# A change to a kernel

A Trainium2 kernel in raw Bass. Each change is traced through the code before it is run; then its result is given, and at the end why.

## The inputs

From the reference program:

~~~python
D_MODEL = 1024
BATCH = 1
SEQ = 512
DEPTH = 2
N_META = 16
POOL_WIDTH = D_MODEL // 2
POOL_WINDOWS = (2, 4, 8, 16)
POOL_GROUPS = len(POOL_WINDOWS)
POOL_GROUP_DIM = POOL_WIDTH // POOL_GROUPS
N_HEADS = 8
QK_NOPE_DIM = 64
QK_ROPE_DIM = 32
QK_HEAD_DIM = QK_NOPE_DIM + QK_ROPE_DIM
V_HEAD_DIM = 64
MLA_WIDTH = N_HEADS * V_HEAD_DIM
KV_LORA_RANK = 256
Q_LORA_RANK = 768
ROPE_THETA = 10000.0
NORM_EPS = 1e-6
Q_BLOCK = 128
MASK_VALUE = -1e30
IN_SPLITS = (POOL_WIDTH, POOL_WIDTH, Q_LORA_RANK, KV_LORA_RANK, QK_ROPE_DIM, MLA_WIDTH, D_MODEL, D_MODEL)
D_IN = sum(IN_SPLITS)
IN_SPLIT_POINTS = tuple(int(v) for v in np.cumsum(IN_SPLITS)[:-1])
DEPTH_2 = 1
N_ATTN_HEADS = 8
SUB_HEAD_DIM = 64
V_HEAD_DIM_2 = 2 * SUB_HEAD_DIM
ATTN_WIDTH = N_ATTN_HEADS * V_HEAD_DIM_2
LAMBDA_BASE = 0.8
LAMBDA_AMP = 0.6
LAMBDA_RATE = 0.3
LRU_WIDTH = 1024
LRU_BLOCKS = 8
LRU_BLOCK_DIM = LRU_WIDTH // LRU_BLOCKS
CONV_WIDTH = 4
CONV_PAD_LEFT = (CONV_WIDTH - 1) // 2
LRU_C = 8.0
def setup_inputs(seed=0):
    out = dict(first_inputs(seed))
    for name, value in second_inputs(seed + 1).items():
        if name != "x":
            out[name + "_2"] = value
    return out
def setup_inputs(seed=0):
    import zlib
    import numpy as np
    out = dict(_drawn_inputs(seed))
    spreads = {}
    factors = {'norm_gain': 3.384,
     'pool_scale': 7.432,
     'q_a_norm_gain': 8.0,
     'kv_a_norm_gain': 8.0,
     'q_norm_gain': 8.0,
     'k_norm_gain': 8.0,
     'b_gates_2': 47.126,
     'q_norm_gain_2': 24.272,
     'k_norm_gain_2': 12.934,
     'attn_subln_gain_2': 109.695,
     'lru_ba_2': 200.0,
     'lru_bi_2': 200.0,
     'norm2_gain_2': 9.779,
     'b_group_router_2': 34.634,
     'b_expert_router_2': 44.8,
     'norm1_gain_2': 3.254,
     'lambda_q1_2': 6.163,
     'lambda_k1_2': 5.797,
     'lambda_k2_2': 5.626,
     'conv_w_2': 27.728,
     'conv_b_2': 64.0,
     'lru_wa_2': 45.512,
     'lru_wi_2': 43.408,
     'lru_lambda_2': 41.824,
     'w_lru_o_2': 8.0}
    for name, (base, spread) in spreads.items():
        noise = np.random.default_rng([zlib.crc32(name.encode()), seed]).standard_normal(out[name].shape)
        drawn = base * np.exp(spread * noise) if base else spread * noise
        out[name] = __import__('jax').numpy.asarray(drawn.astype(out[name].dtype))
    for name, factor in factors.items():
        out[name] = (out[name] * factor).astype(out[name].dtype)
    return out
~~~

## The kernel

This version passes the check below. Parts that the changes do not touch are left out, as marked.

~~~python
import math
from contextlib import ExitStack
import numpy as np
import concourse.bass as bass
from concourse import mybir
from concourse.alu_op_type import AluOpType as ALU
F32 = mybir.dt.float32
I32 = mybir.dt.int32
F32R = mybir.dt.float32r
U32 = mybir.dt.uint32
ACT = mybir.ActivationFunctionType
AX = mybir.AxisListType
P = 128
D = 1024
DC = D // P
SEQ = 512
META = 16
T = META + SEQ
HALF = T // 2
LAYERS = 2
HEADS = 8
NOPE, ROPE, VD = 64, 32, 64
QK = NOPE + ROPE
QR, KVR = 768, 256
QC, KC = QR // P, KVR // P
POOLW = 512
PG = POOLW // P
# ... lines 28 to 33 left out
C_U, C_Z, C_Q, C_ROPE, C_ZM, C_GP, C_GM = 0, 512, 1024, 2048, 2080, 2592, 3616
R_L, R_A, R_B, R_R, R_S, R_X, R_M, R_W, R_P, R_Q, R_WT, R_END = (
# ... lines 36 to 41 left out
LOW = 2 * SLOT_F
ACCS = 4
# ... lines 44 to 56 left out
S = SEQ
QT = S // P
# ... lines 59 to 103 left out
class Counts:
# ... lines 105 to 107 left out
        self.slots = {}
        self.inside = None
        self.layer, self.before = None, {}
    def mark(self, sem, label=None, by=1):
        if self.layer == 0:
            self.before.setdefault(sem.name, self.value.get(sem.name, 0))
        self.value[sem.name] = self.value.get(sem.name, 0) + by
        if label is not None:
            assert (sem.name, label, self.layer) not in self.marks, label
# ... lines 117 to 136 left out
    def at(self, sem, label, back=0):
        if self.known is None:
            return 1
        marks = self.known.marks
        if self.layer is not None and back and self.layer == 0:
            return self.known.before[sem.name]
        if self.layer is not None and (sem.name, label, self.layer) in marks:
            return marks[sem.name, label, self.layer - back][1]
        key = (sem.name, label, None)
        loop, v = marks[key if key in marks else (sem.name, label, LAYERS - 1)]
        return self._value(sem.name, loop, v, back)
# ... lines 148 to 150 left out
        slots = self.known.slots
        return next(slots[label, x] for x in (self.layer, None, LAYERS - 1) if (label, x) in slots)
# ... lines 153 to 156 left out
def program(nc, a, out, known=None, debug=None):
    n = Counts(known)
    mark, at, now = n.mark, n.at, n.now
    with ExitStack() as ctx:
# ... lines 161 to 168 left out
        ring, ring_split = sb_split("ring", [P, LOW + DC * T])
# ... lines 170 to 176 left out
        qk, qk_split = sb_split("qk", [P, 2 * HEADS, T])
# ... lines 178 to 232 left out
        vflat = v_split[:, :, :].rearrange("p c t -> p (c t)")
        cn_up, cn_low = [work_split[:, c, :] for c in range(QC + KC)], [latent_split[:, c, :] for c in range(QC + KC)]
        flat_of = lambda x: x[:, :, :].rearrange("p c t -> p (c t)")
# ... lines 236 to 251 left out
        h2_low = [ring_split[:, LOW + c * T:LOW + c * T + S] for c in range(DC)]
        h2_up = [h_split[:, c, 0:S] for c in range(DC)]
# ... lines 254 to 258 left out
        q2, k2 = qk[:, 0:DC, 0:S], qk[:, DC:, 0:S]
        workf = work[:, :, :].rearrange("p c t -> p (c t)")
        v2 = workf[:, 0:QT * D].rearrange("p (j n) -> p j n", j=QT)
        merged = work[:, :, 0:S]
        lru_x = latent
        gelu = [zp[:, c, 0:S] if c < PG else o[:, c - PG, 0:S] for c in range(DC)]
        tmp = [v[:, i, :] for i in range(NT)]
        probs2 = [[gate[:, c, 0:S] for c in range(2)], [krope[:, c, 0:S] for c in range(2)],
                  [v[:, c, :] for c in range(2)]]
        padf = upad[:, :, :].rearrange("p c t -> p (c t)")
        probsT2 = [padf[:, i * S:(i + 1) * S].rearrange("p (j q) -> p j q", j=QT) for i in range(4)]
# ... lines 270 to 297 left out
        R = o[:, :, :].rearrange("p c t -> p (c t)")
        rot2 = const[:, K_ROT2:K_ROT2 + P]
        blocks = const[:, K_BD:K_BD + P]
        acc = ctx.enter_context(nc.psum_tensor("acc", [P, ACCS, 2, 512], F32))
        psum_filled = sem("psum_filled")
        act_evacuated = sem("act_evacuated")
        dve_evacuated = sem("dve_evacuated")
        act_made = sem("act_made")
        dve_made = sem("dve_made")
        pool_made = sem("pool_made")
# ... lines 308 to 341 left out
        def layer_granules(layer):
# ... lines 343 to 345 left out
            gp, gm = cut("gp", w, C_GP, 256, 4), cut("gm", w, C_GM, 256, 4)
# ... lines 347 to 392 left out
        for over in ("+",):
            shapes1["gate" + over], shapes1["up" + over] = (0, DC, HID), (1, DC, HID)
            shapes1["down" + over] = (2, HID // P, D)
        background = ([("z", i) for i in range(PG)] + [("pg", i) for i in range(PG)]
                      + [x for m in range(DC) for x in (("gp", m), ("yp", m))])
        items_of = [[(hd, i) for hd in range(HEADS) for i in tiles_of(l)] for l in range(LAYERS)]
        def background_at(step, steps):
            lo, hi = -(-step * len(background) // steps), -(-(step + 1) * len(background) // steps)
            return background[lo:hi]
        def gate_uses():
            order = []
            for x in background:
                if x[0] in ("z", "gp"):
                    order.append(x)
            order += [("zm", c) for c in range(PG)] + [("gm", m) for m in range(DC)]
            return {x: i for i, x in enumerate(order)}, order
        gate_no, gate_order = gate_uses()
        def gate_reader(x):
            return {"z": ("zs", x[1]), "gp": ("yp", x[1]), "zm": ("og", x[1]), "gm": ("mg", x[1])}[x[0]]
# ... lines 412 to 419 stand in the diff
            return tiles[3 * (u % 4):3 * (u % 4) + 3]
        JOBS_A = ([(("c", j), f"cq{j // 2}", j % 2) for j in range(QC + KC)]
                  + [(("u", j), f"u{j // 2}", j % 2) for j in range(PG)] + [(("rope", 0), "rope", 0)])
        JOBS_B = ([(("z", j), f"z{j // 2}", j % 2) for j in range(PG)]
                  + [x for m in range(DC) for x in ((("gp", m), f"gp{m // 2}", m % 2), (("yp", m), f"pup{m // 4}", m % 4))])
        JOBS_C = ([(("zm", j), f"zm{j // 2}", j % 2) for j in range(PG)]
                  + [x for m in range(DC) for x in ((("gm", m), f"gm{m // 2}", m % 2), (("ym", m), f"mup{m // 4}", m % 4))]
                  + [(("out", m), f"wo{m // 2}", m % 2) for m in range(DC)])
# ... lines 428 to 438 stand in the diff
                  + [(("v2w", g, j), f"v{g}", j) for g in range(4) for j in range(2)]
                  + [(("lx", c), f"lx{c // 2}", c % 2) for c in range(DC)]
                  + [(("lg", c), f"lg{c // 2}", c % 2) for c in range(DC)]
# ... lines 442 to 444 left out
        job_no2 = {x[0]: i for i, x in enumerate(JOBS_2)}
        EARLY2 = job_no2["lg", 0]
        up2 = [x[:, :, :].rearrange("p c t -> p (c t)")[:, i * D:(i + 1) * D].rearrange("p (k m) -> p k m", k=DC)
               for x in (o_split, zp_split) for i in range(2)]
        up2_late = [x[:, :, :].rearrange("p c t -> p (c t)")[:, 0:D].rearrange("p (k m) -> p k m", k=DC)
                    for x in (trig_split, krope_split)]
        def weight2_up(i):
            return up2[i % 4] if i < EARLY2 else up2_late[i % 2]
        def wide_up(i):
            x = (o_split, zp_split)[i // 2 % 2][:, :, :].rearrange("p c t -> p (c t)")[:, 0:2 * D]
            return x.rearrange("p (j k m) -> p j k m", j=2, k=DC)
        def columns2(name, j, of=ring):
            return weight2(name, of)[:, :, j * P:(j + 1) * P]
        LOW_BY_POOL = [job_no2["lx", c] for c in range(4, DC)]
# ... lines 459 to 480 left out
        def _(sp):
# ... lines 482 to 484 left out
            sp.wait_ge(pool_made, at(pool_made, "vrows"))
# ... lines 486 to 494 left out
            def load_granule(i, name, src):
                slot = PLACE1[i]
                before = [x for x, place in zip(LAST1[:i], PLACE1) if place == slot]
                if before or n.layer:
                    last = before[-1] if before else [x for x, place in zip(LAST1, PLACE1) if place == slot][-1]
                    sp.wait_ge(psum_filled, at(psum_filled, spent_in(last), back=not before))
# ... lines 501 to 557 left out
            for name in GRANULES2:
# ... lines 559 to 561 left out
                else:
                    last = [x for x, place in zip(LAST1, PLACE1) if place == slot][-1]
                    sp.wait_ge(psum_filled, at(psum_filled, spent_in(last)))
# ... lines 565 to 576 left out
                if name == "q0":
                    sp.wait_ge(dve_made, at(dve_made, ("tok", "kv", NT - 1)))
                    sp.dma_start(trig[:, :, 0:S], a["rotary"]).then_inc(const_loaded, 16)
# ... lines 580 to 618 left out
            if debug is not None:
# ... lines 620 to 623 left out
        def _(pe):
            jobs = []
            def released(before, by, layer):
                here, n.layer = n.layer, layer
                pe.wait_ge(by, at(by, before))
                n.layer = here
# ... lines 630 to 644 stand in the diff
            def loaded(name):
                slot = shapes1[name][0]
                pe.wait_ge(w1_loaded[slot], at(w1_loaded[slot], name))
            def product(label, reader, lhs, rhs, rows_=P, at_row=0, before=None):
                dst = accumulator(label, reader)
                for k, w in enumerate(lhs):
                    if before:
                        before(k)
                    for half in range(2):
                        ins = nc.tensor.matmul(dst[at_row:at_row + rows_, half, 0:HALF], w,
                                               rhs(k)[:, half * HALF:(half + 1) * HALF],
                                               start=(k == 0), stop=(k == len(lhs) - 1),
                                               skip_group_check=True)
                done(ins, label)
            def product_split(label, reader, up, low, before=None):
                jobs_, j = job_no[label]
                _, name, column = jobs_[j]
                dst = accumulator(label, reader)
                by = pool_made if jobs_ is JOBS_B else dve_made
                pe.wait_ge(by, at(by, ("wlow",) + label))
                w1, w0 = weight_up(jobs_, j), columns(name, column, ring_split)
                last, rows_ = w1.shape[1] - 1, w1.shape[2]
                for k in range(last + 1):
                    if before:
                        before(k)
                    for half in range(2):
                        c = slice(half * HALF, (half + 1) * HALF)
                        for i, (w, x) in enumerate(((w1, up[k]), (w1, low[k]), (w0, up[k]))):
                            ins = nc.tensor.matmul(dst[0:rows_, half, 0:HALF], w[:, k, :], x[:, c],
                                                   start=(k == 0 and i == 0), stop=(k == last and i == 2),
                                                   skip_group_check=True)
                done(ins, label)
            def first_products():
                dst = [accumulator(("c", c), act_evacuated) for c in range(2)]
                for k in range(DC):
                    pe.wait_ge(dve_made, at(dve_made, ("hlow", k)))
                    for c in range(2):
                        if k == 0:
                            pe.wait_ge(dve_made, at(dve_made, ("wlow", "c", c)))
                        w1, w0 = weight_up(JOBS_A, c), columns("cq0", c, ring_split)
                        for half in range(2):
                            t = slice(half * HALF, (half + 1) * HALF)
                            for i, (w, x) in enumerate(((w1, h_up[k]), (w1, h_low[k]), (w0, h_up[k]))):
                                ins = nc.tensor.matmul(dst[c][:, half, 0:HALF], w[:, k, :], x[:, t],
                                                       start=(k == 0 and i == 0), stop=(k == DC - 1 and i == 2),
                                                       skip_group_check=True)
# ... lines 691 to 697 left out
            pe.wait_ge(pool_made, at(pool_made, "vrows"))
# ... lines 699 to 719 left out
            pe.wait_ge(pool_made, at(pool_made, "ones"))
            for n.layer in range(LAYERS):
                items, units = items_of[n.layer], units_of[n.layer]
                STEPS, UNITS = len(items) + 3, len(units)
                chunk = lambda x: (lambda k: x[:, k, :])
                first_products()
                for c in range(2, QC + KC):
                    product_split(("c", c), act_evacuated, h_up, h_low)
                    if c == 2:
                        product("ss_h", act_evacuated, [ones[:, :]], lambda k: sum_sq,
                                before=lambda k: pe.wait_ge(square_sum, at(square_sum, "sum", back=1)))
                for j in range(PG):
                    product_split(("u", j), dve_evacuated, h_up, h_low)
                    if j == 0:
                        pe.wait_ge(pool_made, at(pool_made, "ckv_sum"))
# ... lines 735 to 737 left out
                def unit(j):
# ... lines 739 to 742 left out
                    if kind == "kv" and i == 0:
                        pe.wait_ge(dve_made, at(dve_made, ("wlow", "kvb")))
                    for k in range(count):
# ... lines 746 to 748 left out
                        if kind == "q":
                            if begins and k % 2 == 0:
                                pe.wait_ge(pool_made, at(pool_made, ("wlow", "qb", k // 2)))
                            w1 = q_up[k // 2][:, k % 2 * 2 * width:(k % 2 + 1) * 2 * width]
                            w0 = weight(f"qb{k // 2}", ring_split)[:, k % 2, :]
                        else:
                            w1, w0 = kv_up[:, k * D:(k + 1) * D], weight("kvb", ring_split)[:, k, :]
                        up, low = cn_up[first + k][:, t0:t0 + nt], cn_low[first + k][:, t0:t0 + nt]
                        for half in range(2):
                            c = slice(half * width, (half + 1) * width)
                            for part, (x, w) in enumerate(((up, w1), (low, w1), (up, w0))):
                                ins = nc.tensor.matmul(dst[0:nt, half, 0:width], x, w[:, c],
                                                       start=(k == 0 and part == 0), stop=(k == count - 1 and part == 2),
                                                       skip_group_check=True)
# ... lines 763 to 785 left out
                def scores(s):
                    hd, i = items[s]
# ... lines 788 to 796 left out
                def turn(s):
                    hd, i = items[s]
# ... lines 799 to 806 left out
                def values(s):
                    hd, i = items[s]
# ... lines 809 to 812 left out
                    for j in range(i + 1):
                        nk = TILES[j][1]
                        ins = nc.tensor.matmul(dst[r:r + VD, 0, 0:nt], v[0:nk, j, hd * VD:(hd + 1) * VD],
                                               probsT[s % 2][0:nk, j, 0:nt], start=(j == 0), stop=(j == i),
                                               skip_group_check=True)
                    done(ins, ("o", s))
                def back(x):
# ... lines 820 to 829 left out
                    else:
                        product_split(x, dve_evacuated, zp_up, zp_low,
                                      before=(lambda k: pe.wait_ge(pool_made, at(pool_made, ("zplow", k))))
# ... lines 833 to 863 left out
            def product3(label, reader, up, low, before=None):
                i = job_no2[label]
                _, name, j = JOBS_2[i]
                dst = accumulator(label, reader)
                by = pool_made if i in LOW_BY_POOL else dve_made
                pe.wait_ge(by, at(by, ("wlow",) + label))
                w1, w0 = weight2_up(i), columns2(name, j, ring_split)
                for k in range(DC):
                    if before:
                        before(k)
                    for i, (w, x) in enumerate(((w1, up[k]), (w1, low[k]), (w0, up[k]))):
                        ins = nc.tensor.matmul(dst[:, 0, :], w[:, k, :], x, start=(k == 0 and i == 0),
                                               stop=(k == DC - 1 and i == 2), skip_group_check=True)
                done(ins, label)
# ... lines 878 to 881 left out
            product2("ss_1", act_evacuated, [ones[:, :]], lambda k: sum_sq[:, META:T],
                     before=lambda k: pe.wait_ge(square_sum, at(square_sum, "sum")))
            def first_pair():
                dst = [accumulator(("qk", c), act_evacuated) for c in range(2)]
                for c in range(2):
                    pe.wait_ge(dve_made, at(dve_made, ("wlow", "qk", c)))
# ... lines 888 to 893 left out
                for c in range(2):
                    for k in range(DC):
                        if c == 0:
                            pe.wait_ge(pool_made, at(pool_made, ("h2low", k)))
# ... lines 898 to 916 left out
            for g in range(4):
                name = f"v{g}"
                for j in range(2):
                    pe.wait_ge(dve_made, at(dve_made, ("wlow", "v2w", g, j)))
                i = job_no2["v2w", g, 0]
                for pair in range(2):
                    dst = accumulator(("v2", g, pair), act_evacuated)
                    for side in range(2):
                        rows_ = slice((2 * pair + side) * P, (2 * pair + side + 1) * P)
                        w1, w0 = wide_up(i), weight2(name, ring_split)
                        for k in range(DC):
                            for part, (x, w) in enumerate(((h2_up, w1[:, :, k, :]), (h2_low, w1[:, :, k, :]),
                                                           (h2_up, w0[:, k, :]))):
                                ins = nc.tensor.matmul(dst[:, side, 0:WIDE], x[k][:, rows_], w,
# ... lines 931 to 941 stand in the diff
                                           start=True, stop=True)
# ... lines 943 to 949 stand in the diff
                done(ins, ("t2", s))
# ... lines 951 to 970 stand in the diff
                if c >= LAG:
                    pe.wait_ge(act_made, at(act_made, ("sqo", c - LAG)))
                    product2(("oss", c - LAG), act_evacuated, [ones[:, :]], on(tmp[(c - LAG) % 2]))
            def lru(u):
# ... lines 975 to 978 left out
                if d == 0:
                    pe.wait_ge(pool_made, at(pool_made, ("conv", c)))
                dst = accumulator(("lru", u), act_evacuated)
                for kind in range(2):
                    ins = nc.tensor.matmul(dst[:, kind, :], weight2(name)[:, 8 * kind + 4 * d + c % 4, :],
                                           lru_x[:, c, 0:S], start=True, stop=True)
                done(ins, ("lru", u))
# ... lines 986 to 1058 left out
            def three(dst, up, low, w_up_, w_low_, start, stop):
                for i, (x, w) in enumerate(((up, w_up_), (low, w_up_), (up, w_low_))):
                    ins = nc.tensor.matmul(dst, x, w, start=start and i == 0, stop=stop and i == 2,
                                           skip_group_check=True)
# ... lines 1063 to 1174 left out
        def _(act):
# ... lines 1176 to 1194 left out
            def upper(dst, src, label):
                nc.scalar.activation(dst, src, ACT.Copy).then_inc(act_made, 1)
                mark(act_made, label)
            def weights_upper(jobs_, i):
                if i < len(jobs_):
                    label, name, j = jobs_[i]
                    if name == "rope":
                        act.wait_ge(rope_loaded, at(rope_loaded, name))
# ... lines 1203 to 1216 stand in the diff
                        act.wait_ge(psum_filled, at(psum_filled, ("kv", NT - 1)))
                    upper(weight_up(jobs_, i), columns(name, j), ("wup",) + label)
            def weights2_upper(i):
                if i < len(JOBS_2):
# ... lines 1221 to 1223 left out
                    if i < 4:
                        act.wait_ge(psum_filled, at(psum_filled, ("ym" if i < 2 else "out", DC - 1)))
                    elif i == EARLY2:
                        act.wait_ge(dve_made, at(dve_made, ("qkr", 2 * DC - 1)))
                    elif i == EARLY2 + 1:
                        act.wait_ge(psum_filled, at(psum_filled, ("t2", len(items2) - 1)))
                    else:
                        act.wait_ge(psum_filled, at(psum_filled, job_done(i - (4 if i < EARLY2 else 2))))
                    upper(weight2_up(i), columns2(name, j), ("wup",) + label)
            def h_upper(c, of):
                act.wait_ge(dve_evacuated, of)
                g = LV * n.layer + c
                nc.scalar.activation(h_up[c], hres[:, c, :], ACT.Copy, scale=vecs[:, g:g + 1]).then_inc(act_made, 1)
# ... lines 1237 to 1247 left out
            for n.layer in range(LAYERS):
                items, units = items_of[n.layer], units_of[n.layer]
                STEPS, UNITS = len(items) + 3, len(units)
# ... lines 1251 to 1257 left out
                for c in range(QC + KC):
                    src = result(("c", c))
                    if c == 0:
                        act.wait_ge(square_sum, at(square_sum, "sum", back=1))
                    nc.scalar.activation(flat2(work[:, c, :]), src, ACT.Square)
                    nc.scalar.activation(flat2(latent[:, c, :]), src, ACT.Copy).then_inc(act_evacuated, 1)
# ... lines 1264 to 1345 left out
                for s in range(STEPS):
                    if s < len(items):
                        hd, i = items[s]
# ... lines 1349 to 1364 left out
                    if 2 <= s < len(items) + 2:
                        hd, i = items[s - 2]
# ... lines 1367 to 1372 left out
                        ins = nc.scalar.activation(probsT[s % 2][0:META, 0, 0:nt], src[0:META, 0, 0:nt], ACT.Copy)
                        if i:
                            ins = nc.scalar.activation(probsT[s % 2][:, 1:i + 1, 0:nt], src[:, 1:i + 1, 0:nt], ACT.Copy)
                        ins.then_inc(act_evacuated, 1)
                        mark(act_evacuated, ("t", s - 2))
                    if s >= 3:
                        hd, i = items[s - 3]
# ... lines 1380 to 1382 left out
                        r = VD * (hd % 2)
                        nc.scalar.activation(o[r:r + VD, hd // 2, t0:t0 + nt], acc[r:r + VD, slot, 0, 0:nt],
                                             ACT.Copy).then_inc(act_evacuated, 1)
                        mark(act_evacuated, ("o", s - 3))
                    for x in background_at(s, STEPS):
                        if x[0] == "pg":
                            act.wait_ge(dve_evacuated, at(dve_evacuated, x))
# ... lines 1390 to 1402 stand in the diff
                def merged_upper(m):
                    act.wait_ge(dve_made, at(dve_made, ("mg", m)))
                    upper(m_up[m], work[:, m, :], ("mup", m))
                for m in range(DC):
                    act.wait_ge(dve_evacuated, at(dve_evacuated, ("gm", m)))
# ... lines 1408 to 1422 stand in the diff
                        h_upper(m, of)
                        n.layer = here
                    squares(m, ("out", m), ("sq", m))
                    if m in (4, 5) and here + 1 < LAYERS:
                        n.layer = here + 1
                        weights_upper(JOBS_A, m - 4)
# ... lines 1429 to 1434 left out
            def result2(label):
                act.wait_ge(psum_filled, at(psum_filled, label))
                return acc[:, n.slot((label)), 0, :]
            def evacuated(ins, label):
                ins.then_inc(act_evacuated, 1)
                mark(act_evacuated, label)
# ... lines 1441 to 1468 left out
            for g in range(4):
                for pair in range(2):
                    result2(("v2", g, pair))
                    slot = n.slot(("v2", g, pair))
                    evacuated(nc.scalar.activation(v2[:, 2 * pair:2 * pair + 2, g * WIDE:(g + 1) * WIDE],
                                                   acc[:, slot, :, 0:WIDE], ACT.Copy), ("v2", g, pair))
# ... lines 1475 to 1478 left out
            for s in range(STEPS2):
                if s < len(items2):
                    act.wait_ge(psum_filled, at(psum_filled, ("s2", s)))
                    act.wait_ge(dve_made, at(dve_made, ("max2", s)))
                    if s >= 3:
                        act.wait_ge(psum_filled, at(psum_filled, ("t2", s - 3)))
                    slot = n.slot(("s2", s))
                    for c in range(2):
                        b = 2 * (s % 2) + c
                        ins = nc.scalar.activation(probs2[s % 3][c], acc[:, slot, c, :], ACT.Exp, scale=SCALE2,
# ... lines 1489 to 1495 stand in the diff
                    weights2_upper(EARLY2)
                if 2 <= s < len(items2) + 2:
                    src = result2(("t2", s - 2)).rearrange("p (j q) -> p j q", j=QT)
                    if s >= 6:
                        act.wait_ge(psum_filled, at(psum_filled, ("o2", s - 6)))
# ... lines 1501 to 1508 stand in the diff
            def output_squares(c):
                if c >= 2:
                    act.wait_ge(psum_filled, at(psum_filled, ("oss", c - 2)))
                act.wait_ge(act_evacuated, at(act_evacuated, ("o2", len(items2) - 1)))
                made(nc.scalar.activation(tmp[c % 2], q2[:, c, :], ACT.Square), ("sqo", c))
            for c in range(2):
                output_squares(c)
            for c in range(DC + LAG):
                if c < DC:
                    evacuated(nc.scalar.activation(gelu[c], result2(("lg", c)), ACT.Copy), ("lg", c))
                    weights2_upper(job_no2["lg", c] + 2)
                if c >= LAG:
# ... lines 1521 to 1523 left out
                    elif i == 0:
                        act.wait_ge(pool_made, at(pool_made, ("conv", DC - 1)))
# ... lines 1526 to 1550 left out
            def gate2(label, col, i):
# ... lines 1552 to 1554 left out
                if i == 1 or i == 0:
                    act.wait_ge(psum_filled, at(psum_filled, ("t2", len(items2) - 1)))
# ... lines 1557 to 1707 left out
        def _(dve):
# ... lines 1709 to 1721 left out
            def evacuated(ins, label):
                ins.then_inc(dve_evacuated, 1)
                mark(dve_evacuated, label)
# ... lines 1725 to 1755 left out
            def weights_lower(jobs_, i):
                if i < len(jobs_):
                    label, name, j = jobs_[i]
                    lower(columns(name, j, ring_split), columns(name, j), weight_up(jobs_, i),
                          ("wlow",) + label, ("wup",) + label)
# ... lines 1761 to 1801 left out
            for n.layer in range(LAYERS):
                items, units = items_of[n.layer], units_of[n.layer]
                STEPS, UNITS = len(items) + 3, len(units)
# ... lines 1805 to 1861 left out
                def mixed(g):
                    w = 2 ** (g + 1)
                    dve.wait_ge(pool_made, at(pool_made, ("window", g)))
# ... lines 1865 to 1883 left out
                def unit_normed(j):
# ... lines 1885 to 1891 left out
                    part = y[:, :, NOPE:]
# ... lines 1893 to 1951 left out
                def normalise(s):
                    hd, i = items[s]
# ... lines 1954 to 1959 left out
                for s in range(STEPS):
                    if s < len(items):
                        hd, i = items[s]
# ... lines 1963 to 1969 left out
                        chain(nc.vector.tensor_reduce(top, src[:, 0:t0 + nt], AX.X, ALU.max))
                        made(ts(top, top, -SCALE1, None, ALU.mult), ("max", s))
                    if 1 <= s <= len(items):
# ... lines 1973 to 1979 stand in the diff
                    g = gate[:, gate_no["zm", c] % 2, :]
                    chain(stt(out=g, in0=g, scalar=1.0, in1=krope[:, c % 2, :], op0=ALU.add, op1=ALU.mult))
                    if c == 0:
                        dve.wait_ge(act_evacuated, at(act_evacuated, ("o", len(items) - 1)))
                        if n.layer == LAYERS - 1:
                            dve.wait_ge(pool_made, at(pool_made, "no_meta"))
                    made(nc.vector.tensor_tensor(o[:, c, :], o[:, c, :], g, ALU.mult), ("og", c))
                for c in range(PG):
                    src = result(("zm", c))
                    if c >= 2:
                        dve.wait_ge(dve_made, at(dve_made, ("og", c - 2)))
                    evacuated(nc.vector.tensor_tensor(flat2(krope[:, c % 2, :]), src, flat2(inv[:, :]), ALU.mult),
# ... lines 1992 to 1998 stand in the diff
                def merged_lower(m):
                    lower(m_low[m], work[:, m, :], m_up[m], ("mlow", m), ("mup", m))
                for m in range(DC):
# ... lines 2002 to 2008 stand in the diff
                    dve.wait_ge(act_made, at(act_made, ("tanh", "gm", m)))
                    g = gate[:, gate_no["gm", m] % 2, :]
                    evacuated(stt(out=flat2(g), in0=flat2(g), scalar=1.0, in1=src, op0=ALU.add, op1=ALU.mult),
# ... lines 2012 to 2025 stand in the diff
                        n.layer = here + 1
                        if m:
                            h_lower(m - 1)
                        if m in (4, 5):
                            weights_lower(JOBS_A, m - 4)
# ... lines 2031 to 2041 left out
            def result2(label):
                dve.wait_ge(psum_filled, at(psum_filled, label))
                return acc[:, n.slot((label)), 0, :]
# ... lines 2045 to 2055 left out
            def qk_turned(c):
# ... lines 2057 to 2061 left out
                dve.wait_ge(pool_made, at(pool_made, ("cos", c)))
# ... lines 2063 to 2087 left out
            def weigh(s):
                dve.wait_ge(act_evacuated, at(act_evacuated, ("s2", s)))
# ... lines 2090 to 2095 left out
            for s in range(STEPS2):
                if s < len(items2):
                    dve.wait_ge(psum_filled, at(psum_filled, ("s2", s)))
# ... lines 2099 to 2163 left out
            for m in range(DC):
                if m == 0:
                    dve.wait_ge(act_evacuated, at(act_evacuated, ("o2", len(items2) - 1)))
# ... lines 2167 to 2243 left out
            evacuated(nc.vector.tensor_copy(R[:, R_P:R_P + 80], src[:, 0:80]), "places")
            dve.wait_ge(dve_evacuated, at(dve_evacuated, "places"))
# ... lines 2246 to 2375 left out
        def _(pool):
            nc.gpsimd.memset(vrows2, 0.0).then_inc(pool_step, 1)
            mark(pool_step)
            nc.gpsimd.memset(vrows, 0.0).then_inc(pool_made, 1)
            mark(pool_made, "vrows")
            nc.gpsimd.memset(ones[:, :], 1.0).then_inc(pool_made, 1)
# ... lines 2382 to 2402 left out
            def low_part(dst, src, up, of, label):
                pool.wait_ge(act_made, at(act_made, of))
                nc.gpsimd.tensor_tensor(dst, src, up.bitcast(F32), ALU.subtract).then_inc(pool_made, 1)
# ... lines 2406 to 2410 left out
            for n.layer in range(LAYERS):
                pool.wait_ge(square_sum, at(square_sum, "sum", back=1))
                for c in range(1, QC + KC):
# ... lines 2414 to 2425 left out
                    else:
                        ins.then_inc(pool_made, 1)
# ... lines 2428 to 2432 left out
                for g in range(PG):
# ... lines 2434 to 2452 left out
                    ins.then_inc(pool_made, 1)
# ... lines 2454 to 2554 left out
~~~

## The check

Each version is built for the chip and then run in the instruction-level simulator with its race detector on. The run must end, and the outputs must be finite and agree with the reference within bounds. A version can fail by a data race, a semaphore race, a deadlock, NaN or inf, wrong values, a read of memory that it has not written, or a refusal by the build. The simulator fills memory that was never written with NaN and refuses most reads of bytes that still belong to an earlier tile.

## Change 1, to the kernel above

~~~diff
--- before.py
+++ after.py
@@ -412,8 +412,12 @@
         LAG = 4
         items2 = [(hd, i) for hd in range(HEADS) for i in range(QT)]
         STEPS2 = len(items2) + 3
+        LX_PASSES = 3 * DC
+        passes_at = [0, LX_PASSES] + [5] * (len(items2) - 2) + [9, 9, 0]
+        passes_to = [sum(passes_at[:step]) for step in range(STEPS2 + 1)]
+        assert passes_to[-1] == DC * LX_PASSES
         def background2_at(step):
-            return range((step * DC) // STEPS2, ((step + 1) * DC) // STEPS2)
+            return range(passes_to[step] // LX_PASSES, passes_to[step + 1] // LX_PASSES)
         lru_units = [(d, c) for c0 in range(0, DC, 2) for d in range(DIRS) for c in (c0, c0 + 1)]
         def unit_tiles(u):
             tiles = [k2[:, i, :] for i in range(DC)] + [padf[:, i * S:(i + 1) * S] for i in range(4)]
@@ -428,11 +432,13 @@
         job_no = {x[0]: (jobs_, i) for jobs_ in (JOBS_A, JOBS_B, JOBS_C) for i, x in enumerate(jobs_)}
         up_early = [flat_of(o_split)[:, i * D:(i + 1) * D] for i in range(2)] \
             + [flat_of(zp_split)[:, 2 * (PAD + T):2 * (PAD + T) + D]]
-        up_last = [vflat[:, i * D:(i + 1) * D] for i in range(2)]
+        up_last = [flat_of(qk_split)[:, HEADS * T + i * D:HEADS * T + (i + 1) * D] for i in range(4)]
         up_middle = [kropef_split[:, 0:D], flat_split[:, 3 * T + 2 * NT * P:3 * T + 2 * NT * P + D]]
+        def places_up(jobs_):
+            return up_early if jobs_ is JOBS_A else up_middle if jobs_ is JOBS_B else up_last
         def weight_up(jobs_, i):
             _, name, _ = jobs_[i]
-            places = up_early if jobs_ is JOBS_A else up_middle if jobs_ is JOBS_B else up_last
+            places = places_up(jobs_)
             x = places[i % len(places)].rearrange("p (k m) -> p k m", m=P)
             return x[:, :, 0:QK] if name == "rope" else x[:, 0:shapes1[name][1], :]
         JOBS_2 = ([(("qk", c), f"{'qk'[c // DC]}{c % DC // 2}", c % 2) for c in range(2 * DC)]
@@ -630,15 +636,16 @@
             def accumulator(label, reader):
                 slot = len(jobs) % ACCS
                 if len(jobs) >= ACCS:
-                    released(*jobs[-ACCS])
-                jobs.append((label, reader, n.layer))
+                    for x in jobs[-ACCS]:
+                        released(*x)
+                jobs.append([(label, reader, n.layer)])
                 n.slots[label, n.layer] = slot
                 return acc[:, slot, :, :]
             def done(ins, label):
                 ins.then_inc(psum_filled, 1)
                 mark(psum_filled, label)
             def drained():
-                last = {x[1].name: x for x in jobs[-ACCS:]}
+                last = {x[1].name: x for users in jobs[-ACCS:] for x in users}
                 for x in last.values():
                     released(*x)
                 jobs.clear()
@@ -931,11 +938,36 @@
                                                        start=(k == 0 and part == 0),
                                                        stop=(k == DC - 1 and part == 2), skip_group_check=True)
                     done(ins, ("v2", g, pair))
+            before2 = jobs[-ACCS:]
+            before2 = {(len(jobs) - len(before2) + i) % ACCS: users for i, users in enumerate(before2)}
+            users2 = {}
+            def place2_of(label, reader, slot, part):
+                for x in [users2[slot, part]] if (slot, part) in users2 else before2.get(slot, []):
+                    released(*x)
+                users2[slot, part] = (label, reader, n.layer)
+                n.slots[label, n.layer] = slot
+                return acc[:, slot, :, :]
+            def lx_passes(step):
+                for x in range(passes_to[step], passes_to[step + 1]):
+                    c, x = divmod(x, LX_PASSES)
+                    k, part = divmod(x, 3)
+                    label, i = ("lx", c), job_no2["lx", c]
+                    if x == 0:
+                        by = pool_made if i in LOW_BY_POOL else dve_made
+                        pe.wait_ge(by, at(by, ("wlow",) + label))
+                        lx_at.append(place2_of(label, act_evacuated, 2, 1)[:, 1, :])
+                    w1, w0 = weight2_up(i), columns2(f"lx{c // 2}", c % 2, ring_split)
+                    w, moved = ((w1, h2_up), (w1, h2_low), (w0, h2_up))[part]
+                    ins = nc.tensor.matmul(lx_at[-1], w[:, k, :], moved[k], start=x == 0, stop=x == LX_PASSES - 1,
+                                           skip_group_check=True)
+                    if x == LX_PASSES - 1:
+                        done(ins, label)
+            lx_at = []
             def scores2(s):
                 hd, i = items2[s]
                 if s == 0:
                     pe.wait_ge(dve_made, at(dve_made, ("qkr", 2 * DC - 1)))
-                dst = accumulator(("s2", s), act_evacuated)
+                dst = place2_of(("s2", s), act_evacuated, s % 2, 0)
                 for c in range(2):
                     r = slice(SUB * c, SUB * c + SUB)
                     ins = nc.tensor.matmul(dst[:, c, :], q2[r, hd, i * P:(i + 1) * P], k2[r, hd, :],
@@ -943,7 +975,7 @@
                 done(ins, ("s2", s))
             def turn2(s):
                 pe.wait_ge(dve_made, at(dve_made, ("p2", s)))
-                dst = accumulator(("t2", s), act_evacuated)
+                dst = place2_of(("t2", s), act_evacuated, 2, 0)
                 for j in range(QT):
                     ins = nc.tensor.transpose(dst[:, 0, j * P:(j + 1) * P], probs2[s % 3][0][:, j * P:(j + 1) * P],
                                               ident)
@@ -951,20 +983,20 @@
             def values2(s):
                 hd, i = items2[s]
                 pe.wait_ge(act_evacuated, at(act_evacuated, ("t2", s)))
-                dst = accumulator(("o2", s), act_evacuated)
+                dst = place2_of(("o2", s), act_evacuated, 3, s % 2)
                 for j in range(QT):
-                    ins = nc.tensor.matmul(dst[:, 0, 0:P], v2[:, j, hd * P:(hd + 1) * P], probsT2[s % 4][:, j, :],
+                    ins = nc.tensor.matmul(dst[:, s % 2, 0:P], v2[:, j, hd * P:(hd + 1) * P], probsT2[s % 4][:, j, :],
                                            start=(j == 0), stop=(j == QT - 1))
                 done(ins, ("o2", s))
             for s in range(STEPS2):
                 if s < len(items2):
                     scores2(s)
-                for c in background2_at(s):
-                    product3(("lx", c), act_evacuated, h2_up, h2_low)
+                lx_passes(s)
                 if 2 <= s < len(items2) + 2:
                     turn2(s - 2)
                 if s >= 3:
                     values2(s - 3)
+            jobs[:] = [[x for (slot, part), x in users2.items() if slot == i] for i in range(ACCS)]
             for c in range(DC + LAG):
                 if c < DC:
                     product3(("lg", c), act_evacuated, h2_up, h2_low)
@@ -1203,14 +1235,14 @@
                     else:
                         slot = shapes1[name][0]
                         act.wait_ge(w1_loaded[slot], at(w1_loaded[slot], name))
-                    depth = 3 if jobs_ is JOBS_A else 2
+                    depth = len(places_up(jobs_))
                     if i >= depth:
                         act.wait_ge(psum_filled, at(psum_filled, jobs_[i - depth][0]))
                     elif jobs_ is JOBS_A:
                         if n.layer:
                             act.wait_ge(psum_filled, at(psum_filled, ("ym" if i < 2 else "out", DC - 1), back=1))
                     elif jobs_ is JOBS_C:
-                        act.wait_ge(psum_filled, at(psum_filled, ("o", len(items_of[n.layer]) - 1)))
+                        act.wait_ge(psum_filled, at(psum_filled, ("s", len(items_of[n.layer]) - 1)))
                     elif i == 0:
                         act.wait_ge(psum_filled, at(psum_filled, "k_pe"))
                     else:
@@ -1390,13 +1422,14 @@
                             upper(zp_up[x[1]], zp[:, x[1], :], ("zpup", x[1]))
                         else:
                             weights_upper(JOBS_B, job_no[x][1] + 2)
-                for i in range(2):
-                    weights_upper(JOBS_C, i)
+                    if s in (STEPS - 3, STEPS - 2):
+                        weights_upper(JOBS_C, 2 * (s - STEPS + 3))
+                        weights_upper(JOBS_C, 2 * (s - STEPS + 3) + 1)
                 for c in range(PG):
                     act.wait_ge(dve_evacuated, at(dve_evacuated, ("zm", c)))
                     nc.scalar.activation(gate_free(("zm", c)), krope[:, c % 2, :], ACT.Tanh, scale=0.5).then_inc(act_made, 1)
                     mark(act_made, ("tanh", "zm", c))
-                    weights_upper(JOBS_C, c + 2)
+                    weights_upper(JOBS_C, c + 4)
                 for c in range(PG):
                     act.wait_ge(dve_made, at(dve_made, ("og", c)))
                     upper(o_up[c], o[:, c, :], ("oup", c))
@@ -1408,15 +1441,15 @@
                     g = gate[:, gate_no["gm", m] % 2, :]
                     nc.scalar.activation(g, g, ACT.Tanh, scale=0.5).then_inc(act_made, 1)
                     mark(act_made, ("tanh", "gm", m))
-                    weights_upper(JOBS_C, job_no["gm", m][1] + 2)
+                    weights_upper(JOBS_C, job_no["gm", m][1] + 4)
                     if m:
                         merged_upper(m - 1)
-                    weights_upper(JOBS_C, job_no["ym", m][1] + 2)
+                    weights_upper(JOBS_C, job_no["ym", m][1] + 4)
                 merged_upper(DC - 1)
                 nc.scalar.activation(small[:, 14:15], small[:, 1:2], ACT.Sqrt)
                 here = n.layer
                 for m in range(DC):
-                    weights_upper(JOBS_C, job_no["out", m][1] + 2)
+                    weights_upper(JOBS_C, job_no["out", m][1] + 4)
                     if here + 1 < LAYERS:
                         of = at(dve_evacuated, ("out", m))
                         n.layer = here + 1
@@ -1489,7 +1522,8 @@
                                                    bias=rt[:, 0, b:b + 1], accum_out=rt[:, 0, 4 + b:5 + b])
                     evacuated(ins, ("s2", s))
                 for c in background2_at(s):
-                    evacuated(nc.scalar.activation(lru_x[:, c, 1:1 + S], result2(("lx", c)), ACT.Copy), ("lx", c))
+                    result2(("lx", c))
+                    evacuated(nc.scalar.activation(lru_x[:, c, 1:1 + S], acc[:, 2, 1, :], ACT.Copy), ("lx", c))
                     if job_no2["lx", c] + 4 < EARLY2:
                         weights2_upper(job_no2["lx", c] + 4)
                 if s == STEPS2 - 4:
@@ -1501,8 +1535,9 @@
                     evacuated(nc.scalar.activation(probsT2[(s - 2) % 4], src, ACT.Copy), ("t2", s - 2))
                 if s >= 3:
                     hd, i = items2[s - 3]
-                    evacuated(nc.scalar.activation(q2[:, hd, i * P:(i + 1) * P], result2(("o2", s - 3))[:, 0:P],
-                                                   ACT.Copy), ("o2", s - 3))
+                    result2(("o2", s - 3))
+                    evacuated(nc.scalar.activation(q2[:, hd, i * P:(i + 1) * P],
+                                                   acc[:, 3, (s - 3) % 2, 0:P], ACT.Copy), ("o2", s - 3))
             weights2_upper(EARLY2 + 1)
             act.wait_ge(dve_made, at(dve_made, "neg_abs"))
             made(nc.scalar.activation(decay[:, 1, :], decay[:, 1, :], ACT.Exp), "lam_e")
@@ -1973,7 +2008,7 @@
                         normalise(s - 1)
                     for x in background_at(s, STEPS):
                         back(x)
-                for i in range(2):
+                for i in range(4):
                     weights_lower(JOBS_C, i)
                 def out_gated(c):
                     dve.wait_ge(act_made, at(act_made, ("tanh", "zm", c)))
@@ -1992,7 +2027,7 @@
                               ("zm", c))
                     if c:
                         out_gated(c - 1)
-                    weights_lower(JOBS_C, c + 2)
+                    weights_lower(JOBS_C, c + 4)
                 out_gated(PG - 1)
                 for c in range(PG):
                     lower(o_low[c], o[:, c, :], o_up[c], ("olow", c), ("oup", c))
@@ -2002,7 +2037,7 @@
                     src = result(("gm", m))
                     evacuated(nc.vector.tensor_tensor(flat2(gate_free(("gm", m))), src, flat2(inv[:, :]), ALU.mult),
                               ("gm", m))
-                    weights_lower(JOBS_C, job_no["gm", m][1] + 2)
+                    weights_lower(JOBS_C, job_no["gm", m][1] + 4)
                     if m:
                         merged_lower(m - 1)
                     src = result(("ym", m))
@@ -2012,14 +2047,14 @@
                               ("ym", m))
                     dve.wait_ge(dve_evacuated, at(dve_evacuated, ("ym", m)))
                     made(nc.vector.tensor_tensor(work[:, m, :], work[:, m, :], g, ALU.add), ("mg", m))
-                    weights_lower(JOBS_C, job_no["ym", m][1] + 2)
+                    weights_lower(JOBS_C, job_no["ym", m][1] + 4)
                 merged_lower(DC - 1)
                 here = n.layer
                 for m in range(DC):
                     src = result(("out", m))
                     evacuated(stt(out=flat2(hres[:, m, :]), in0=src, scalar=0.25, in1=flat2(hres[:, m, :]),
                                   op0=ALU.mult, op1=ALU.add), ("out", m))
-                    weights_lower(JOBS_C, job_no["out", m][1] + 2)
+                    weights_lower(JOBS_C, job_no["out", m][1] + 4)
                     if here + 1 < LAYERS:
                         if m:
                             dve.wait_ge(dve_evacuated, at(dve_evacuated, ("out", m - 1)))
~~~

### Trace

1. Hunks in order.
- `passes_at`, `passes_to`, `background2_at`: new schedule of the `lx` products.
- `up_last` moves from `vflat` (2 places) to `qk_split`, offsets `HEADS*T + i*D` (4 places); `places_up` added.
- `accumulator`, `drained`: `jobs` entries become lists of users.
- `place2_of`, `lx_passes`: fixed PSUM places; `lx` in slot 2 half 1.
- `scores2` to slot `s % 2`; `turn2` to slot 2 half 0; `values2` to slot 3 half `s % 2`; `jobs[:]` rebuilt.
- `weights_upper`: depth 4 for JOBS_C; first wait changes from `("o", last)` to `("s", last)`.
- ACT: JOBS_C uppers 0..3 move inside the step loop; lookahead +2 becomes +4.
- ACT reads `acc[:, 2, 1, :]` and `acc[:, 3, (s-3) % 2, 0:P]`.
- DVE: `weights_lower` for 0..3, lookahead +4.

2. Pass counts. `len(items2)` = 8*4 = 32, STEPS2 = 35. `passes_at` has 2 + 30 + 3 = 35 entries; the sum is 24 + 150 + 18 = 192 = 8*24, so the assert holds. `passes_to`: [0]=0, [1]=0, [2]=24, [s]=24+5(s-2) to [32]=174, [33]=183, [34]=192, [35]=192. Product c ends at pass 24(c+1): c=0 in step 1, c=1 in step 6 (44..48 holds 47), c=2 in step 11, c=3 step 16, c=4 step 21, c=5 step 25 (139..143), c=6 step 30, c=7 step 33. `background2_at` uses the same table, so ACT evacuates c in the step where PE finishes it.

3. PSUM banks. `acc` is [P, 4, 2, 512] fp32, each half one 2 KiB bank: s2 in banks 0-1 or 2-3, t2 bank 4, lx bank 5, o2 banks 6 and 7. Does another `start=True` clear the bits of the open lx group? The Trainium skill, page "PSUM — Partial Sum Buffer", states that a first matmul clears bits only in the bank holding its output, and that collisions go by bank and quadrant. Transposes write bank 4, lx bank 5, so the interleaved group survives and ACT may read bank 4 while PE writes bank 5.

4. Releases. Slot 0: s2(0) waits on `before2[0]`, s2(2) on `act_evacuated ("s2",0)`. ACT's Exp follows `wait dve_made ("max2", s)`, so DVE's read of the scores is done by then. Before the loop the last four jobs are v2 (2,0)..(3,1); the index `(len(jobs)-4+i) % ACCS` equals each job's slot. Keys (2,0), (2,1), (3,0), (3,1) each wait on `before2` at first use. t2(s) waits on ACT's t2(s-1); o2(s) waits on o2(s-2), same bank. After the loop `jobs` has 4 entries, so `lg 0` takes slot 0 and releases `jobs[-4]` = s2(30); slot 2 releases t2(31) and lx 7; slot 3 releases o2(30), o2(31). All banks are covered.

5. Deadlock in the second attention? PE step s order: scores2(s), lx passes, turn2(s-2), values2(s-3); ACT step s order: s2, lx, t2(s-2), o2(s-3). Step 6: PE ends lx 1 with pass 47, then pass 48 opens lx 2 and waits `act_evacuated ("lx",1)`. ACT step 6 needs s2(6), t2(3), then lx 1, all issued earlier by PE, and max2(6) from DVE. It then runs `weights2_upper(lx1+4)`, waiting on `job_done(i-4)` = lx 1, done. Step 1: lx 0 ends at pass 23; lx 1 opens in step 2. turn2(s-2) waits ACT t2(s-3) from step s-1. No cycle among these.

6. `wlow` for lx 4..7 comes from Pool (`LOW_BY_POOL`). lx 4 opens in step 16 (pass 96), needing `wup lx4` from ACT step 1; lx 7 opens in step 30, needing `wup lx7` from ACT step 16 (c=3). Pool's order is in left-out lines. For lx 0..3 DVE's `wlow` position is also left out; lx 0 is now needed at step 1, earlier than step 4 before, and lx 1 at step 2. If DVE makes them before its step loop there is no cycle; the lines do not show it. `EARLY2` = lg 0: c=4..7 give `lx c + 4 < EARLY2` false. At `s == STEPS2-4` = 31, `weights2_upper(EARLY2)` waits on `qkr`, and writes `up2_late`, separate from `up2`. `EARLY2+1` waits on t2(31), which PE issues in step 33 after lx 7 ends.

7. `up_last` range. `qk` has 16*528 = 8448 elements per partition; places cover 4224..8320, inside rows 8..15. Which data sit there in the first part is left out; the rows `HEADS..` are read by `scores`, if they hold keys, and the new wait is `("s", len(items)-1)`. The last scores issue at step len(items)-1 = STEPS-4; ACT writes at STEPS-3 and STEPS-2 after that wait. The Trainium skill, page "TensorE: Matmul & The Clock Gate", states matmuls complete in program order, so all earlier scores are done. `turn` reads probabilities and `values` reads `v` and `probsT`; whether the probabilities alias `qk` is not printed.

8. JOBS_B uppers: `up_middle[1]` lies in `flat_split`, whose definition is left out, at 3T + 2*NT*P; with NT=5 that is 2864..3888, below 4224 even if it is `qk`. The h/o/zp/m splits (`h_low`, `m_low`, `o_low`, `zp_low`) are defined in left-out lines 178-232. `h2_low` is printed in `ring`; `m_low`, `o_low`, `zp_low` are live during JOBS_C, and an alias with rows 8..15 of `qk` cannot be tested.

9. Reuse of the four places. Upper i waits on `psum_filled` job i-4, whose PE product waited on DVE `wlow` i-4, so both readers are finished. JOBS_C has 4 + 16 + 8 = 28 jobs. ACT: after tanh zm c, upper c+4 waits zm c, done. In trip m: upper gm(m)+4 waits gm m, done; upper ym(m)+4 waits ym m. PE's ym m needs `olow` and its `wlow`, issued by DVE two trips earlier. DVE trip m: `weights_lower(gm+4)` needs ACT's upper, after tanh gm m, after DVE's evacuation of gm m: ordered. Last trips: ym 7 is index 19, upper 23 = out 3; out m gives 24+m, valid for m<4. Upper 24 waits on out 0, which needs `mlow 7` after `merged_upper(7)`, issued earlier by ACT. No cycle.

10. Early uppers 0..3 are zm0..zm3, granules `zm0` and `zm1`, waiting `w1_loaded`. Does `zm1` load in time? Its SP load waits on `spent_in(last)` of the slot's prior occupant. `PLACE1` is left out. If that occupant is a background granule, it is spent by step STEPS-1 at the latest: `background_at(STEPS-1)` may hold the last items. A background of 24 items over about 35-43 steps: the last item lands where ceil((step+1)*24/steps) first reaches 24, i.e. step STEPS-2 when 24/steps exceeds one half. The uppers come after the background loop in that ACT step, and PE's yp 7 in step STEPS-2 needs nothing from ACT's later instructions, so even that case resolves.

11. Later writers of `qk` rows 8..15 include the next layer's key transposes and `k2`. They follow PE products issued after `out 7`, the last reader, and evacuations wait on `psum_filled` of those later products. ACT's last upper write (27) precedes out 7 through `wlow`.

12. Weighing. No printed line shows a fault: banks are distinct, each reuse waits on its reader, loops close without a cycle. The riskiest new access is ACT's write into `qk` rows 8..15 during the last attention steps, closed by `act.wait_ge(psum_filled, at(psum_filled, ("s", len(items_of[n.layer]) - 1)))`. Residual risk lies in unseen aliases and DVE's `wlow` placement. The forecast is a pass.

Verdict before the run: it passes the check (chance of passing: 77 in 100).

### Result

The version passed the check. It also gave the right result on a Trainium2 chip.

## Why change 1 passed

A near version failed with a data race:

~~~text
PsumBankConflict: PSUM bank conflict (core 0): PE WRITE(acc) and the earlier Activation READ(acc) both use PSUM bank 6, partitions 0-31, and nothing orders them: the earlier instruction is Activation instruction #767 and engine PE is only synchronized with Activation instructions through #766.
Prior Instruction I-14148 : ACT Activation wait:S[psum_filled]>=468 out=[dt.float32@qk_set:[[8448, 128], [1, 128]]] in=[dt.float32@acc_set+3072:[[4096, 128], [1, 128]], 0, 1, 0] func=ActivationFunctionType.Copy  update:S[act_evacuated]++1
[cut]
~~~

From that version to this one (the hunks that bear on the fault; 2 others are left out):

~~~diff
--- before.py
+++ after.py
@@ -956,5 +956,5 @@
                         by = pool_made if i in LOW_BY_POOL else dve_made
                         pe.wait_ge(by, at(by, ("wlow",) + label))
-                        lx_at.append(place2_of(label, act_evacuated, 3, 1)[:, 1, :])
+                        lx_at.append(place2_of(label, act_evacuated, 2, 1)[:, 1, :])
                     w1, w0 = weight2_up(i), columns2(f"lx{c // 2}", c % 2, ring_split)
                     w, moved = ((w1, h2_up), (w1, h2_low), (w0, h2_up))[part]
@@ -976,7 +976,7 @@
             def turn2(s):
                 pe.wait_ge(dve_made, at(dve_made, ("p2", s)))
-                dst = place2_of(("t2", s), act_evacuated, 2, s % 2)
+                dst = place2_of(("t2", s), act_evacuated, 2, 0)
                 for j in range(QT):
-                    ins = nc.tensor.transpose(dst[:, s % 2, j * P:(j + 1) * P], probs2[s % 3][0][:, j * P:(j + 1) * P],
+                    ins = nc.tensor.transpose(dst[:, 0, j * P:(j + 1) * P], probs2[s % 3][0][:, j * P:(j + 1) * P],
                                               ident)
                 done(ins, ("t2", s))
@@ -984,7 +984,7 @@
                 hd, i = items2[s]
                 pe.wait_ge(act_evacuated, at(act_evacuated, ("t2", s)))
-                dst = place2_of(("o2", s), act_evacuated, 3, s % 4 + 2)
+                dst = place2_of(("o2", s), act_evacuated, 3, s % 2)
                 for j in range(QT):
-                    ins = nc.tensor.matmul(dst[:, 0, s % 4 * P:(s % 4 + 1) * P], v2[:, j, hd * P:(hd + 1) * P], probsT2[s % 4][:, j, :],
+                    ins = nc.tensor.matmul(dst[:, s % 2, 0:P], v2[:, j, hd * P:(hd + 1) * P], probsT2[s % 4][:, j, :],
                                            start=(j == 0), stop=(j == QT - 1))
                 done(ins, ("o2", s))
@@ -1539,5 +1538,5 @@
                     result2(("o2", s - 3))
                     evacuated(nc.scalar.activation(q2[:, hd, i * P:(i + 1) * P],
-                                                   acc[:, 3, 0, (s - 3) % 4 * P:((s - 3) % 4 + 1) * P], ACT.Copy), ("o2", s - 3))
+                                                   acc[:, 3, (s - 3) % 2, 0:P], ACT.Copy), ("o2", s - 3))
             weights2_upper(EARLY2 + 1)
             act.wait_ge(dve_made, at(dve_made, "neg_abs"))
~~~

The change replaces rotating PSUM slots with fixed places, and, after a key's first use, `place2_of` makes PE wait only on the previous user of the same `(slot, part)` key. Unless another wait orders the accesses, that is safe only if no two keys share a bank. The Trainium skill, page "PSUM — Partial Sum Buffer", states the rule: two engines collide on the same bank and quadrant even at different columns.

Each half of `acc` is 512 fp32, one bank. `place2_of(("o2", s), act_evacuated, 3, s % 2)` with `dst[:, s % 2, 0:P]` puts o2(s) in bank 6 or 7. PE waits for ACT's copy of o2(s-2), the last reader of that bank, while ACT may still read o2(s-1) in the other.

The near version used key `s % 4 + 2` and wrote `dst[:, 0, s % 4 * P:(s % 4 + 1) * P]`: four keys, all in bank 6. The key then made o2(s) wait on o2(s-4) at most, and the wait on t2(s) in `values2` reaches back only to ACT's copy of o2(s-2), so the copy of o2(s-1) was unordered. In the message, I-14148 reads `acc_set+3072` (3072/512 = bank 6, column 0) into `qk` at offset 0, which is head 0, tile 0: the copy of o2(0). PE is synchronized only through ACT #766, the instruction just before it, which fits o2(1) as the PE write: `values2(1)` waits on t2(1), the ACT copy just before that of o2(0). Message and skill page agree.

Freeing bank 7 for o2 moved lx to `2, 1` (bank 5) and confined t2 to `2, 0` (bank 4).

The trace in hindsight. Steps 3 and 4 decided it: no bank shared by two places, and "o2(s) waits on o2(s-2), same bank".

Step 6's "earlier than step 4 before" stands: the old `(step * DC) // STEPS2` ranges first hold c=0 at step 4, as 40//35 = 1. One clause of step 10 is false: `background_at(STEPS-1)` cannot hold the last items, since by that step's own count the items end at step STEPS-2 and the last range is empty; its conclusion does not depend on it.

Step 12 named ACT's write into `qk` rows 8..15 as riskiest; the near run points at the o2 banks instead.

Steps 6, 7, 8 and 10 rested on left-out lines (`wlow` order, aliases of `qk`, `PLACE1`); step 8 guessed NT=5. The pass, with the right result on the chip, clears the deadlock and alias doubts for this run.

To carry over. When a raw Bass change assigns PSUM places by hand and tracks reuse by key, map every key to its bank and check that each PE write waits on the last ACT or DVE access to that bank and quadrant, not just to the same columns.
